# Odd (MLA) mixer: vector-engine work in place of GpSimd for weight splitting, key scaling and query rotation, and a different PSUM tag for the attention probability transposes

A Trainium2 kernel in Tile, reviewed for correctness before it was run.

## The reference

~~~python
import jax, jax.numpy as jnp
from jax import lax
import numpy as np
D_MODEL = 1024
BATCH = 1
SEQ = 512
DEPTH = 2
N_EVEN = (DEPTH + 1) // 2
N_ODD = DEPTH // 2
D_PLE = 256
D_FF = 2816
EPS = 1e-6
N_NORMS = 5
NEG_BIG = -1e30
F_MIN = 1e-6
LB_MAX = 0.999
A_HEADS = 8
A_HEAD_DIM = 64
A_WIDTH = A_HEADS * A_HEAD_DIM
A_CHUNK = 128
B_HEADS = 4
B_KEY_DIM = 128
B_VAL_DIM = 128
B_KW = B_HEADS * B_KEY_DIM
B_VW = B_HEADS * B_VAL_DIM
B_CHUNK = 64
EVEN_IN = 2 * A_WIDTH + 2 * B_KW + 2 * B_VW
EVEN_OUT = A_WIDTH + B_VW
C_HEADS = 8
C_NOPE = 128
C_ROPE = 64
C_V = 128
C_QK = C_NOPE + C_ROPE
Q_LORA = 384
KV_LORA = 256
ODD_IN = Q_LORA + KV_LORA + C_ROPE
ATTN_BLOCK = 128
ROPE_THETA = 10000.0
ATTN_SCALE = C_QK ** -0.5
kernel_name = "hybrid_gmlp_hgrn2_mla_macaron_trunk"
def rms_norm(x, g):
    x32 = x.astype(jnp.float32)
    y = x32 * lax.rsqrt(jnp.mean(x32 * x32, axis=-1, keepdims=True) + EPS)
    return (y * g.astype(jnp.float32)).astype(x.dtype)
def swiglu(h, w_gate, w_up, w_down):
    return (jax.nn.silu(h @ w_gate) * (h @ w_up)) @ w_down
def gmlp_spatial(u, v, v_norm, w_s, b_s):
    bsz, seq = u.shape[:2]
    n_chunks = seq // A_CHUNK
    v = rms_norm(v, v_norm)
    vc = v.reshape(bsz, n_chunks, A_CHUNK, A_HEADS, A_HEAD_DIM)
    causal = jnp.tril(jnp.ones((A_CHUNK, A_CHUNK), dtype=bool))
    w = jnp.where(causal[None], w_s, 0.0).astype(vc.dtype)
    mixed = jnp.einsum('hts,bcshd->bcthd', w, vc) + b_s.T[None, None, :, :, None].astype(vc.dtype)
    return u * mixed.reshape(bsz, seq, A_HEADS, A_HEAD_DIM)
def hgrn2_chunkwise(q, log_f, k, v):
    bsz, seq = q.shape[:2]
    n = seq // B_CHUNK
    def to_chunks(t):
        t = t.astype(jnp.float32).reshape(bsz, n, B_CHUNK, B_HEADS, t.shape[-1])
        return jnp.transpose(t, (1, 0, 3, 2, 4))
    qc, kc, vc = to_chunks(q), to_chunks(k), to_chunks(v)
    bc = jnp.cumsum(to_chunks(log_f), axis=3)
    causal = jnp.tril(jnp.ones((B_CHUNK, B_CHUNK), dtype=bool))[:, :, None]
    def step(state, xs):
        q_, k_, v_, b_ = xs
        diff = b_[:, :, :, None, :] - b_[:, :, None, :, :]
        decay = jnp.exp(jnp.where(causal, diff, NEG_BIG))
        scores = jnp.einsum('bhtd,bhtsd->bhts', q_, decay * k_[:, :, None, :, :])
        o = jnp.einsum('bhts,bhse->bhte', scores, v_)
        o = o + jnp.einsum('bhtd,bhde->bhte', q_ * jnp.exp(b_), state)
        b_last = b_[:, :, -1:, :]
        state = jnp.exp(b_last)[:, :, 0, :, None] * state + jnp.einsum(
            'bhsd,bhse->bhde', k_ * jnp.exp(b_last - b_), v_)
        return state, o
    state0 = jnp.zeros((bsz, B_HEADS, B_KEY_DIM, B_VAL_DIM), jnp.float32)
    _, oc = lax.scan(step, state0, (qc, kc, vc, bc))
    return jnp.transpose(oc, (1, 0, 3, 2, 4)).reshape(bsz, seq, B_HEADS, B_VAL_DIM)
def even_mixer(h, w_in, v_norm, w_s, b_s, lb, out_norm, w_out):
    bsz, seq, _ = h.shape
    z = h @ w_in
    a_u, a_v, b_q, b_f, b_i, b_g = jnp.split(
        z, [A_WIDTH, 2 * A_WIDTH, 2 * A_WIDTH + B_KW, 2 * A_WIDTH + 2 * B_KW,
            2 * A_WIDTH + 2 * B_KW + B_VW], axis=-1)
    a_u = jax.nn.gelu(a_u).reshape(bsz, seq, A_HEADS, A_HEAD_DIM)
    a_v = jax.nn.gelu(a_v).reshape(bsz, seq, A_HEADS, A_HEAD_DIM)
    a_out = gmlp_spatial(a_u, a_v, v_norm, w_s, b_s).reshape(bsz, seq, A_WIDTH)
    zf = b_f.astype(jnp.float32)
    f = lb + (1.0 - lb) * jax.nn.sigmoid(zf)
    log_f = jnp.log(jnp.maximum(f, F_MIN))
    k = 1.0 - f
    o = hgrn2_chunkwise(b_q.reshape(bsz, seq, B_HEADS, B_KEY_DIM),
                        log_f.reshape(bsz, seq, B_HEADS, B_KEY_DIM),
                        k.reshape(bsz, seq, B_HEADS, B_KEY_DIM),
                        b_i.reshape(bsz, seq, B_HEADS, B_VAL_DIM))
    o = rms_norm(o, out_norm).astype(h.dtype) * jax.nn.silu(b_g.reshape(bsz, seq, B_HEADS, B_VAL_DIM))
    mixed = jnp.concatenate([a_out, o.reshape(bsz, seq, B_VW)], axis=-1)
    return mixed @ w_out
def rotate_half(x, cos, sin):
    x1, x2 = jnp.split(x, 2, axis=-1)
    return jnp.concatenate([x1 * cos - x2 * sin, x2 * cos + x1 * sin], axis=-1).astype(x.dtype)
def mla_mixer(h, positions, w_in, q_a_norm, kv_a_norm, w_q_b, w_kv_b, q_norm, k_norm, w_out):
    bsz, seq, _ = h.shape
    z = h @ w_in
    c_q, c_kv, k_rope = jnp.split(z, [Q_LORA, Q_LORA + KV_LORA], axis=-1)
    q = (rms_norm(c_q, q_a_norm) @ w_q_b).reshape(bsz, seq, C_HEADS, C_QK)
    kv = (rms_norm(c_kv, kv_a_norm) @ w_kv_b).reshape(bsz, seq, C_HEADS, C_NOPE + C_V)
    k_nope, v = jnp.split(kv, [C_NOPE], axis=-1)
    k_rope = jnp.broadcast_to(k_rope[:, :, None, :], (bsz, seq, C_HEADS, C_ROPE))
    k = jnp.concatenate([k_nope, k_rope], axis=-1)
    q = rms_norm(q, q_norm)
    k = rms_norm(k, k_norm)
    inv_freq = ROPE_THETA ** (-jnp.arange(0, C_ROPE, 2, dtype=jnp.float32) / C_ROPE)
    ang = positions.astype(jnp.float32)[..., None] * inv_freq
    cos = jnp.cos(ang)[:, :, None, :]
    sin = jnp.sin(ang)[:, :, None, :]
    q = jnp.concatenate([q[..., :C_NOPE], rotate_half(q[..., C_NOPE:], cos, sin)], axis=-1)
    k = jnp.concatenate([k[..., :C_NOPE], rotate_half(k[..., C_NOPE:], cos, sin)], axis=-1)
    q = jnp.transpose(q, (0, 2, 1, 3))
    k = jnp.transpose(k, (0, 2, 1, 3))
    v = jnp.transpose(v, (0, 2, 1, 3))
    n_blocks = seq // ATTN_BLOCK
    q_blocks = jnp.transpose(q.reshape(bsz, C_HEADS, n_blocks, ATTN_BLOCK, C_QK), (2, 0, 1, 3, 4))
    key_pos = jnp.arange(seq)
    def attend(args):
        qb, start = args
        s = jnp.einsum('bhqd,bhkd->bhqk', qb, k).astype(jnp.float32) * ATTN_SCALE
        q_pos = start + jnp.arange(ATTN_BLOCK)
        s = jnp.where(key_pos[None, :] <= q_pos[:, None], s, NEG_BIG)
        pr = jax.nn.softmax(s, axis=-1).astype(v.dtype)
        return jnp.einsum('bhqk,bhkd->bhqd', pr, v)
    out = lax.map(attend, (q_blocks, jnp.arange(n_blocks) * ATTN_BLOCK))
    out = jnp.transpose(out, (1, 0, 3, 2, 4)).reshape(bsz, seq, C_HEADS * C_V)
    return out @ w_out
def per_layer_embedding(h, p_i, w_gate, w_proj, post_norm):
    return rms_norm(jax.nn.sigmoid(h @ w_gate) * (p_i @ w_proj), post_norm)
def setup_inputs(seed: int = 0) -> dict:
    key = jax.random.key(seed)
    ks = jax.random.split(key, 32)
    f32 = jnp.float32
    def nrm(k, shape, fan_in):
        return jax.random.normal(k, shape, f32) * (fan_in ** -0.5)
    def gain(k, shape):
        return 1.0 + 0.02 * jax.random.normal(k, shape, f32)
    x = jax.random.normal(ks[0], (BATCH, SEQ, D_MODEL), f32)
    p = jax.random.normal(ks[1], (DEPTH, BATCH, SEQ, D_PLE), f32)
    offset = jax.random.randint(ks[2], (BATCH, 1), 0, 1024, dtype=jnp.int32)
    positions = offset + jnp.arange(SEQ, dtype=jnp.int32)[None, :]
    return {
        'x': x,
        'p': p,
        'positions': positions,
        'norm_gains': gain(ks[3], (DEPTH, N_NORMS, D_MODEL)),
        'ffn_w_gate': nrm(ks[4], (DEPTH, 2, D_MODEL, D_FF), D_MODEL),
        'ffn_w_up': nrm(ks[5], (DEPTH, 2, D_MODEL, D_FF), D_MODEL),
        'ffn_w_down': nrm(ks[6], (DEPTH, 2, D_FF, D_MODEL), D_FF),
        'ple_w_gate': nrm(ks[7], (DEPTH, D_MODEL, D_MODEL), D_MODEL),
        'ple_w_proj': nrm(ks[8], (DEPTH, D_PLE, D_MODEL), D_PLE),
        'even_w_in': nrm(ks[9], (N_EVEN, D_MODEL, EVEN_IN), D_MODEL),
        'gmlp_v_norm': gain(ks[10], (N_EVEN, A_HEADS, A_HEAD_DIM)),
        'gmlp_w_s': nrm(ks[11], (N_EVEN, A_HEADS, A_CHUNK, A_CHUNK), A_CHUNK),
        'gmlp_b_s': 1.0 + 0.01 * jax.random.normal(ks[12], (N_EVEN, A_HEADS, A_CHUNK), f32),
        'hgrn_lb_raw': 0.5 * jax.random.normal(ks[13], (N_EVEN, B_KW), f32),
        'hgrn_out_norm': gain(ks[14], (N_EVEN, B_VAL_DIM)),
        'even_w_out': nrm(ks[15], (N_EVEN, EVEN_OUT, D_MODEL), EVEN_OUT),
        'mla_w_in': nrm(ks[16], (N_ODD, D_MODEL, ODD_IN), D_MODEL),
        'mla_q_a_norm': gain(ks[17], (N_ODD, Q_LORA)),
        'mla_kv_a_norm': gain(ks[18], (N_ODD, KV_LORA)),
        'mla_w_q_b': nrm(ks[19], (N_ODD, Q_LORA, C_HEADS * C_QK), Q_LORA),
        'mla_w_kv_b': nrm(ks[20], (N_ODD, KV_LORA, C_HEADS * (C_NOPE + C_V)), KV_LORA),
        'mla_q_norm': gain(ks[21], (N_ODD, C_QK)),
        'mla_k_norm': gain(ks[22], (N_ODD, C_QK)),
        'mla_w_out': nrm(ks[23], (N_ODD, C_HEADS * C_V, D_MODEL), C_HEADS * C_V),
    }
def reference(x, p, positions, norm_gains, ffn_w_gate, ffn_w_up, ffn_w_down,
              ple_w_gate, ple_w_proj, even_w_in, gmlp_v_norm, gmlp_w_s, gmlp_b_s,
              hgrn_lb_raw, hgrn_out_norm, even_w_out, mla_w_in, mla_q_a_norm,
              mla_kv_a_norm, mla_w_q_b, mla_w_kv_b, mla_q_norm, mla_k_norm, mla_w_out):
    lb_sm = jax.nn.softmax(hgrn_lb_raw.astype(jnp.float32), axis=0)
    lower_bounds = jnp.clip(jnp.cumsum(lb_sm, axis=0) - lb_sm[0], 0.0, LB_MAX)
    for i in range(DEPTH):
        g = norm_gains[i]
        x = x + 0.5 * swiglu(rms_norm(x, g[0]), ffn_w_gate[i, 0], ffn_w_up[i, 0], ffn_w_down[i, 0])
        h = rms_norm(x, g[1])
        j = i // 2
        if i % 2 == 0:
            m = even_mixer(h, even_w_in[j], gmlp_v_norm[j], gmlp_w_s[j], gmlp_b_s[j],
                           lower_bounds[j], hgrn_out_norm[j], even_w_out[j])
        else:
            m = mla_mixer(h, positions, mla_w_in[j], mla_q_a_norm[j], mla_kv_a_norm[j],
                          mla_w_q_b[j], mla_w_kv_b[j], mla_q_norm[j], mla_k_norm[j], mla_w_out[j])
        x = x + m
        x = x + 0.5 * swiglu(rms_norm(x, g[2]), ffn_w_gate[i, 1], ffn_w_up[i, 1], ffn_w_down[i, 1])
        x = x + per_layer_embedding(rms_norm(x, g[3]), p[i], ple_w_gate[i], ple_w_proj[i], g[4])
    return x
_drawn_inputs = setup_inputs
def setup_inputs(seed=0):
    import zlib
    import numpy as np
    out = dict(_drawn_inputs(seed))
    spreads = {}
    factors = {'gmlp_v_norm': 8.0,
     'gmlp_b_s': 8.0,
     'hgrn_out_norm': 8.0,
     'mla_q_a_norm': 8.0,
     'mla_kv_a_norm': 8.0,
     'mla_q_norm': 8.0,
     'mla_k_norm': 8.0}
    for name, (base, spread) in spreads.items():
        noise = np.random.default_rng([zlib.crc32(name.encode()), seed]).standard_normal(out[name].shape)
        drawn = base * np.exp(spread * noise) if base else spread * noise
        out[name] = __import__('jax').numpy.asarray(drawn.astype(out[name].dtype))
    for name, factor in factors.items():
        out[name] = (out[name] * factor).astype(out[name].dtype)
    return out
~~~

## The kernel before

This version passed the check below.

Parts that the change does not touch are left out, as marked.

~~~python
from contextlib import ExitStack
from itertools import chain, cycle
import concourse.bass as bass
import concourse.tile as tile
from concourse import mybir
from concourse._compat import with_exitstack
F32 = mybir.dt.float32
F32R = mybir.dt.float32r
I32 = mybir.dt.int32
AF = mybir.ActivationFunctionType
ALU = mybir.AluOpType
P = 128
T = 512
TB = T // P
DM = 1024
KD = DM // P
DFF = 2816
KF = DFF // P
DEPTH = 2
EPS = 1e-6
F_MIN = 1e-6
LB_MAX = 0.999
NEG_BIG = -1e30
SCALE = 192.0 ** -0.5
CW = 1024
C_ID, C_BASE, C_LEV, C_NEG, C_ONE, C_INV, C_END = 0, 128, 256, 576, 704, 705, 737
LEVELS = (4, 8, 16, 32, 64)
S_GAIN, S_LB, S_ON, S_VN, S_QA, S_KVA, S_QN, S_KN, S_QR, S_KR, S_BS, S_END = (
# ... lines 29 to 41 left out
class Net:
    def __init__(self, ctx, tc, a, out):
        self.tc, self.nc, self.a, self.out = tc, tc.nc, a, out
        pool = lambda name, bufs, **kw: ctx.enter_context(tc.tile_pool(name=name, bufs=bufs, **kw))
# ... lines 46 to 60 left out
    def ps(self):
        return self.ps_p.tile([P, T], F32, tag="ps", name=self.name("ps"))
    def pb(self):
        return self.ps_p.tile([P, T], F32, tag="pb", name=self.name("pb"))
    def big(self, dt=F32):
        return self.big_p.tile([P, T], dt, tag="big", name=self.name("big"))
    def tmp(self):
        return self.tmp_p.tile([P, T], F32, tag="tmp", name=self.name("tmp"))
    def small(self):
        return self.sm_p.tile([P, P], F32, tag="sm", name=self.name("sm"))
    def tiny(self, n, dt=F32):
        return self.sm_p.tile([P, 32], dt, tag="ty", name=self.name("ty"), bufs=40)[:, :n]
    def weights(self, src, total, unit, keep=False, step=CW, eng=None):
        nc = self.nc
        per = step // unit * unit
        for c0 in range(0, total, per):
            n = min(per, total - c0)
            raw = self.raw_p.tile([P, CW], F32, tag="raw", name=self.name("raw"))
            nc.sync.dma_start(out=raw[:, :n], in_=src[:, c0:c0 + n])
            for u in range(0, n, unit):
                w = min(unit, n - u)
                h = self.big(F32R) if keep else self.wsp.tile([P, T], F32R, tag="wh", name=self.name("wh"))
                l = self.big(F32R) if keep else self.wsp.tile([P, T], F32R, tag="wl", name=self.name("wl"))
                h, l = h[:, :w], l[:, :w]
                self.cut(h, l, raw[:, u:u + w], eng or next(self.cutters))
                yield h, l, w
    def cut(self, h, l, src, eng=None):
        self.nc.scalar.copy(out=h, in_=src)
        (eng or self.nc.vector).tensor_tensor(out=l, in0=src, in1=h.bitcast(F32), op=ALU.subtract)
    def cut_scaled(self, h, l, src, g):
        self.nc.scalar.activation(out=h, in_=src, func=AF.Copy, scale=g)
        self.nc.vector.scalar_tensor_tensor(
            out=l, in0=src, scalar=g, in1=h.bitcast(F32), op0=ALU.mult, op1=ALU.subtract)
    def mm3(self, ps, wh, wl, xh, xl, first, last):
        mm = self.nc.tensor.matmul
        mm(ps, wh, xh, start=first, stop=False)
        mm(ps, wh, xl, start=False, stop=False)
        mm(ps, wl, xh, start=False, stop=last)
    def feat(self, src, x):
        ps = self.ps()
        nk, k = len(x), 0
        for wh, wl, w in self.weights(src, nk * P, T):
            for j in range(0, w, P):
                s = slice(j, j + P)
                self.mm3(ps, wh[:, s], wl[:, s], x[k][0], x[k][1], k == 0, k == nk - 1)
                k += 1
        return ps
    def feats(self, ws, x, pss, t):
        held = [[] for _ in ws]
        for k in range(KD):
            for w, ps, h in zip(ws, pss, held):
                if k % 4 == 0:
                    h[:] = next(w)[:2]
                s = slice(k % 4 * P, (k % 4 + 1) * P)
                self.mm3(ps[:, t], h[0][:, s], h[1][:, s], x[k][0][:, t], x[k][1][:, t], k == 0, k == KD - 1)
            yield
    def tok_steps(self, src, x, width, pss):
        nk, k = len(x), 0
        for wh, wl, w in self.weights(src, nk * width, T // width * width):
            for j in range(0, w, width):
                for tb, o in enumerate(pss):
                    self.mm3t(o, x[k], tb, wh[:, j:j + width], wl[:, j:j + width], k == 0, k == nk - 1)
                k += 1
                yield
    def mm3t(self, o, x, tb, wh, wl, first, last):
        mm, t = self.nc.tensor.matmul, slice(tb * P, (tb + 1) * P)
        mm(o, x[0][:, t], wh, start=first, stop=False)
        mm(o, x[0][:, t], wl, start=False, stop=False)
        mm(o, x[1][:, t], wh, start=False, stop=last)
    def tok_blocks(self, src, x, width):
        nk = len(x)
        ws = []
        for wh, wl, w in self.weights(src, nk * width, T // width * width, eng=self.nc.gpsimd):
            ws += [(wh[:, j:j + width], wl[:, j:j + width]) for j in range(0, w, width)]
        for tb in range(TB):
            o = self.ps()[:, :width]
            for k in range(nk):
                self.mm3t(o, x[k], tb, *ws[k], k == 0, k == nk - 1)
            yield o
    def rsqrt(self, v, n):
        for y in self.rsqrt_steps(v, n):
            pass
        return y
    def rsqrt_steps(self, v, n):
        nc = self.nc
        y = self.tiny(n)
        yi = self.tiny(n, I32)
        a = self.tiny(n)
        nc.vector.tensor_scalar(out=yi, in0=v.bitcast(I32), scalar1=1, scalar2=None, op0=ALU.logical_shift_right)
        nc.vector.tensor_scalar(out=y.bitcast(I32), in0=yi, scalar1=-1.0, scalar2=float(0x5F3759DF), op0=ALU.mult, op1=ALU.add)
        V = nc.vector
        b = self.tiny(n)
        V.tensor_tensor(out=a, in0=y, in1=y, op=ALU.mult)
        V.tensor_tensor(out=a, in0=a, in1=v, op=ALU.mult)
        yield y
        V.scalar_tensor_tensor(out=b, in0=a, scalar=-10.0 / 3.0, in1=a, op0=ALU.add, op1=ALU.mult)
        V.scalar_tensor_tensor(out=y, in0=b, scalar=5.0, in1=y, op0=ALU.add, op1=ALU.mult)
        yield y
        V.tensor_tensor(out=a, in0=y, in1=y, op=ALU.mult)
        V.scalar_tensor_tensor(out=a, in0=a, scalar=-27.0 / 1024.0, in1=v, op0=ALU.mult, op1=ALU.mult)
        yield y
        V.scalar_tensor_tensor(out=y, in0=a, scalar=9.0 / 16.0, in1=y, op0=ALU.add, op1=ALU.mult)
        yield y
    def sums(self, sqs):
        ps = self.pb()
        for i, sq in enumerate(sqs):
            for tb in range(TB):
                c = i * TB + tb
                self.nc.tensor.matmul(ps[:, c:c + 1], sq[:, tb * P:(tb + 1) * P], self.ones, start=True, stop=True)
        return ps[:, :TB * len(sqs)]
    def spread(self, r, c0):
        ps = self.pb()
        for tb in range(TB):
            self.nc.tensor.transpose(
                out=ps[:, tb * P:(tb + 1) * P], in_=r[:, c0 + tb:c0 + tb + 1].to_broadcast([P, P]), identity=self.ident)
        return ps
    def norm_of(self, acc, d):
# ... lines 178 to 181 left out
    def along(self, r):
        rb = self.rb_p.tile([P, T], F32, tag="rb", name=self.name("rb"))
        self.nc.scalar.copy(out=rb, in_=self.spread(r, 0))
        return rb
    def start_stage(self, g):
        self.g = g
        self.acc = self.rb_p.tile([P, T], F32, tag="acc", name=self.name("acc"))
# ... lines 189 to 192 left out
    def done(self, k, t=slice(0, T), later=False):
# ... lines 194 to 197 left out
        if not later:
            self.add_sq(self.acc[:, t], self.x[k][:, t], k == 0, k == KD - 1)
    def add_sq(self, acc, src, first, last):
        nc = self.nc
        if first:
            nc.scalar.activation(out=acc, in_=src, func=AF.Square)
        else:
            sq = self.tmp()[:, :src.shape[1]]
            nc.scalar.activation(out=sq, in_=src, func=AF.Square)
            nc.vector.tensor_tensor(out=acc, in0=acc, in1=sq, op=ALU.add)
    def normed(self, k, rb):
# ... lines 209 to 215 left out
    def combine(self, ns):
        V = self.nc.vector
# ... lines 218 to 245 left out
    def quarters(self, src):
        nc, V = self.nc, self.nc.vector
        raws = [self.raw_p.tile([P, CW], F32, tag="raw", name=self.name("raw")) for _ in range(2)]
        for n, raw in enumerate(raws):
            nc.sync.dma_start(out=raw, in_=src[:, n * CW:(n + 1) * CW])
        w11, w12, w22, w21 = (raws[n // 2][:, n % 2 * T:(n % 2 + 1) * T] for n in range(4))
        t1, t2, t3, t4 = (self.tmp() for _ in range(4))
# ... lines 253 to 257 left out
    def seven(self, ws):
        nc, V = self.nc, self.nc.vector
        H = T // 2
# ... lines 261 to 264 left out
        def product(bank, x, w):
            new = bank not in banks
            if new:
                banks[bank] = (self.ps if bank in "xw" else self.pb)()[:, :H]
            h = self.wsp.tile([P, T], F32R, tag="wh", name=self.name("wh"))
            l = self.wsp.tile([P, T], F32R, tag="wl", name=self.name("wl"))
# ... lines 271 to 296 left out
    def ffn(self, i, f, g_next, embedding=False, tail=None, first=None):
        nc, a = self.nc, self.a
        V = nc.vector
# ... lines 300 to 315 left out
        if first:
            first(0)
        pss = [self.ps(), self.ps(), self.pb(), self.pb()]
        srcs = [w[0, 0], w[0, 1], w[1, 0], w[1, 1]]
        r = rb = None
# ... lines 321 to 326 left out
        if tail is None:
            for k, _ in enumerate(self.feats([self.weights(s, DM, T, step=T) for s in srcs], x, pss, slice(0, T))):
                if first and k + 1 < KD:
                    first(k + 1)
                norm(k, KD - 2 if first else 1)
        else:
            held = [list(self.weights(s, DM, T, keep=True)) for s in srcs]
            next(tail)
            for n, t in enumerate((slice(0, T // 2), slice(T // 2, T))):
# ... lines 336 to 389 left out
        for m in range(3):
            pss.append(self.ps())
            early.append(self.weights(a["w_dn"][i, f, m][:, k0 * P:], (KF - k0) * P, T))
            wh, wl, _ = next(early[m])
            for k in range(4):
                s = slice(k * P, (k + 1) * P)
                self.mm3(pss[m], wh[:, s], wl[:, s], *act[k0 + k], k == 0, False)
        for m in range(3):
            wh, wl, _ = next(early[m])
            for k in range(2):
                s = slice(k * P, (k + 1) * P)
                self.mm3(pss[m], wh[:, s], wl[:, s], *act[k0 + 4 + k], False, k == 1)
        for m in range(KD):
            if embedding and m == KD - 1:
# ... lines 404 to 408 left out
    def project_out(self, w, mixed, g_next, early):
        self.start_stage(g_next)
        group = 3
        pss, held = [], []
        def part(m, k0, k1, wh, wl):
            for k in range(k0, k1):
                s = slice(k % 4 * P, (k % 4 + 1) * P)
                self.mm3(pss[m], wh[:, s], wl[:, s], *mixed[k], k == 0, k == KD - 1)
        ws = [self.weights(w[m], DM, T) for m in range(group)]
        for m in range(group):
            pss.append(self.ps())
# ... lines 420 to 431 left out
    def ple(self, i, g_next):
        nc, a = self.nc, self.a
        V = nc.vector
        H = T // 2
# ... lines 436 to 439 left out
        def projected(half, m):
            t = slice(half * H, (half + 1) * H)
            ps = self.pb()
            if half == 1 and m == KD - 2:
                wh, wl = kept.pop("p")
            else:
                wh, wl, _ = next(wpp[half])
                if m == KD - 2:
                    kept["p"] = wh, wl
            for e in range(2):
                o = ps[:, e * H:(e + 1) * H]
                for k in range(2):
                    s = slice((e * 2 + k) * P, (e * 2 + k + 1) * P)
                    self.mm3(o, wh[:, s], wl[:, s], pt[k][0][:, t], pt[k][1][:, t], k == 0, k == 1)
            return ps
        def gated(half, m, e, ps):
# ... lines 456 to 458 left out
            if half == 0 and m == KD - 2:
                kept[e] = list(self.weights(a["w_pg"][i, m + e], DM, T, keep=True))
            for wh, wl, w in kept[e] if m == KD - 2 else self.weights(a["w_pg"][i, m + e], DM, T):
                for j in range(0, w, P):
                    self.mm3(o, wh[:, j:j + P], wl[:, j:j + P], x[k][0][:, t], x[k][1][:, t], k == 0, k == KD - 1)
                    k += 1
        def evacuate(half, m, pps, gps):
            t = self.tmp()
            r2 = rb[:, half * H:(half + 1) * H].unsqueeze(1).to_broadcast([P, 2, H])
            V.tensor_tensor(out=two(t), in0=two(gps), in1=r2, op=ALU.mult)
            nc.scalar.activation(out=t, in_=t, func=AF.Sigmoid)
            y = self.big()
            V.tensor_tensor(out=y, in0=pps, in1=t, op=ALU.mult)
            start = accs[half] is None
            if start:
                accs[half] = self.big()
            self.add_sq(accs[half], y, start, False)
            ys[half][m] = y
        def finish(half, m, pps):
            gps = self.ps()
            y, acc = self.big(), accs[half]
            ys[half][m] = y
            for e in range(2):
# ... lines 482 to 485 left out
                nc.scalar.activation(out=t, in_=t, func=AF.Sigmoid)
                V.tensor_tensor(out=y[:, u], in0=pps[:, u], in1=t, op=ALU.mult)
                if e:
                    V.tensor_tensor(out=acc[:, :H], in0=acc[:, :H], in1=acc[:, H:], op=ALU.add)
                self.add_sq(acc[:, :H], y[:, u], False, True)
        def tail(half):
            acc = accs[half]
            t = slice(half * H, (half + 1) * H)
            ps = self.pb()
            for tb in range(2):
                nc.tensor.matmul(ps[:, tb:tb + 1], acc[:, tb * P:(tb + 1) * P], self.ones, start=True, stop=True)
# ... lines 497 to 504 left out
            yield
            rb2 = self.pb()
            for tb in range(2):
                nc.tensor.transpose(
                    out=rb2[:, tb * P:(tb + 1) * P], in_=r[:, tb:tb + 1].to_broadcast([P, P]), identity=self.ident)
            if g_next is not None and half == 0:
                self.start_stage(g_next)
            for m in range(0, KD, 2):
                y = ys[half][m]
                if alone:
                    V.tensor_tensor(out=two(y), in0=two(y), in1=rb2[:, :H].unsqueeze(1).to_broadcast([P, 2, H]), op=ALU.mult)
                for e in range(2):
                    o = y[:, e * H:(e + 1) * H]
# ... lines 518 to 520 left out
                xt = self.x_all[:, m * T:(m + 2) * T].rearrange("p (m t) -> p m t", m=2)[:, :, t]
                eng = nc.gpsimd if m % 4 == 0 else V
                eng.tensor_tensor(out=xt, in0=xt, in1=two(y), op=ALU.add)
                if g_next is None:
# ... lines 525 to 554 left out
    def even(self, j, g_next):
# ... lines 556 to 568 left out
        V, S = nc.vector, nc.scalar
# ... lines 570 to 592 left out
        def spatial_values():
            for e in range(2):
                wT = self.tmp()
                nc.sync.dma_start(out=wT, in_=a["w_s"][j][:, e * T:(e + 1) * T])
                wm = self.big()
                nc.gpsimd.affine_select(
                    out=wm, in_=wT, pattern=[[0, 4], [1, P]], compare_op=ALU.is_ge, fill=0.0, base=0, channel_multiplier=-1)
                ws.append(wm)
# ... lines 601 to 612 left out
            for tb, t in enumerate(av):
                t3 = t.rearrange("p (h d) -> p h d", d=64)
                V.tensor_tensor(out=t3, in0=t3, in1=rv[:, 8 * tb:8 * tb + 8].unsqueeze(2).to_broadcast([P, 8, 64]), op=ALU.mult)
        us = {}
        def spatial_gate(m):
# ... lines 618 to 622 left out
        def spatial(m):
            u = us.pop(m)
            ps = self.pb()
            for c in range(TB):
                for e in range(2):
# ... lines 628 to 633 left out
            V.scalar_tensor_tensor(
                out=t.rearrange("p (c t) -> p c t", t=P), in0=ps.rearrange("p (c t) -> p c t", t=P),
                scalar=par[:, S_VN + m:S_VN + m + 1], in1=bs.unsqueeze(1).to_broadcast([P, TB, P]), op0=ALU.mult, op1=ALU.add)
            V.tensor_tensor(out=t, in0=t, in1=u, op=ALU.mult)
            hh, ll = self.big(F32R), self.big(F32R)
# ... lines 639 to 662 left out
        def advance(us):
            nonlocal budget
            budget += us
            while budget > 0 and side:
                g = side.pop(0)
                cost = next(g, None)
                if cost is not None:
                    side.append(g)
                    budget -= cost
        self.share(V, nc.gpsimd)
        ps0, ps1 = self.feat(col(12), x), self.feat(col(8), x)
        r = self.norm_of(self.acc, DM)
# ... lines 675 to 714 left out
    def hgrn_head(self, f, k, q, v, h, outs):
        nc = self.nc
        V, G = nc.vector, nc.gpsimd
# ... lines 718 to 729 left out
        qb4, kb4, qc4, kc4 = by4(qb), by4(kb), by4(qc), by4(kc)
        def mul(e, o, x, y):
            e.tensor_tensor(out=o, in0=x, in1=y, op=ALU.mult)
        mul(V, qb4[:, :, 0], q4[:, :, 0], ra)
        V.tensor_copy(out=qb4[:, :, 1], in_=q4[:, :, 1])
        mul(V, qb4[:, :, 2], q4[:, :, 2], f4[:, :, 2])
        mul(V, qb4[:, :, 3], q4[:, :, 3], s23)
        mul(V, kb4[:, :, 0], k4[:, :, 0], f4[:, :, 1])
        V.tensor_copy(out=kb4[:, :, 1], in_=k4[:, :, 1])
        mul(V, kb4[:, :, 2], k4[:, :, 2], ra2)
        mul(V, kb4[:, :, 3], k4[:, :, 3], rs23)
        mul(V, qc4[:, :, 0], q4[:, :, 0], f4[:, :, 0])
        mul(V, qc4[:, :, 1], q4[:, :, 1], p01)
        mul(V, qc4[:, :, 2], qb4[:, :, 2], p01)
        mul(V, qc4[:, :, 3], qb4[:, :, 3], p01)
        mul(G, kc4[:, :, 0], kb4[:, :, 0], s23)
        mul(G, kc4[:, :, 1], k4[:, :, 1], s23)
        mul(G, kc4[:, :, 2], k4[:, :, 2], f4[:, :, 3])
        V.tensor_copy(out=kc4[:, :, 3], in_=k4[:, :, 3])
        yield 3.0
        ps = self.pb()
        for c in range(TB):
            t = slice(c * P, (c + 1) * P)
            nc.tensor.matmul(ps[:, t], kb[:, t], qb[:, t], start=True, stop=True)
        byc = lambda t: t.rearrange("p (c t) -> p c t", c=TB)
        mask = self.cst[:, C_BASE:C_BASE + P].unsqueeze(1).to_broadcast([P, TB, P])
        V.tensor_tensor(out=byc(sT), in0=byc(ps), in1=mask, op=ALU.mult)
        yield 1.0
        tt = t4
        for li, b in enumerate(LEVELS):
            ps = self.pb()
            n2 = T // (2 * b)
            halves = lambda t: t.rearrange("p (n s b) -> p n s b", s=2, b=b)
# ... lines 763 to 767 left out
            V.copy_predicated(
                out=sT.rearrange("p (c n s b) -> p c n s b", c=TB, s=2, b=b)[:, :, :, 1, :],
                mask=mask.unsqueeze(1).to_broadcast([P, TB, 64 // b, b]),
                data=ps[:, :256].rearrange("p (c n b) -> p c n b", c=TB, b=b))
            t2 = tt[:, :2 * n2].rearrange("p (n s) -> p n s", s=2)
            qr, kl = halves(qc)[:, :, 1, :], halves(kc)[:, :, 0, :]
            V.tensor_tensor(out=qr, in0=qr, in1=t2[:, :, 0:1].to_broadcast([P, n2, b]), op=ALU.mult)
            V.tensor_tensor(out=kl, in0=kl, in1=t2[:, :, 1:2].to_broadcast([P, n2, b]), op=ALU.mult)
            nt = self.small()
            V.tensor_tensor(out=nt[:, :n2], in0=t2[:, :, 0], in1=t2[:, :, 1], op=ALU.mult)
            tt = nt
            yield 1.2
        while len(v) < TB:
            yield 0.5
        ps = self.pb()
        for c in range(TB - 1):
            nc.tensor.transpose(out=ps[:, c * P:(c + 1) * P], in_=kc[:, c * P:(c + 1) * P], identity=self.ident)
# ... lines 785 to 787 left out
        states, sts = [], self.big()
        ps = self.pb()
        for c in range(TB - 1):
            t = slice(c * P, (c + 1) * P)
# ... lines 792 to 801 left out
        yield 0.7
        ps = self.pb()
        for c in range(TB):
            t = slice(c * P, (c + 1) * P)
# ... lines 806 to 812 left out
    def rope_tables(self):
        nc = self.nc
        V = nc.vector
# ... lines 816 to 826 left out
        part, cnt, frac, turns, low = (self.small() for _ in range(5))
        def whole(out, src, scale, unit):
            V.tensor_scalar(out=out, in0=src, scalar1=scale, scalar2=big * unit, op0=ALU.mult, op1=ALU.add)
            V.tensor_scalar(out=out, in0=out, scalar1=-big * unit, scalar2=None, op0=ALU.add)
        for n_part, shift in enumerate((20, 8, -4)):
# ... lines 832 to 859 left out
        for ti, (nm, col) in enumerate((("q", S_QR), ("k", S_KR))):
            for half in range(2):
                g = self.par[:, col + 32 * half:col + 32 * (half + 1)].unsqueeze(1).to_broadcast([P, TB, 32])
                for fi, (fn, tab) in enumerate((("c", cos), ("s", sin))):
                    o = tabs[ti][:, (2 * half + fi) * n:(2 * half + fi + 1) * n]
                    V.tensor_tensor(
                        out=o.rearrange("p (b j) -> p b j", j=32), in0=tab.rearrange("p (b j) -> p b j", j=32), in1=g, op=ALU.mult)
                    self.rt[nm, half, fn] = o
    def rotate(self, V, out, src, nm, nh):
        def tab(half, fn):
            t = self.rt[nm, half, fn].rearrange("p (b j) -> p b j", j=32)
            return t.unsqueeze(2).to_broadcast([P, TB, nh, 32])
        buf = lambda: self.tmp()[:, :TB * nh * 32].rearrange("p (b h j) -> p b h j", h=nh, j=32)
        x1, x2, o1, o2 = src[:, :, :, :32], src[:, :, :, 32:], out[:, :, :, :32], out[:, :, :, 32:]
        t = buf()
        V.tensor_tensor(out=o1, in0=x1, in1=tab(0, "c"), op=ALU.mult)
# ... lines 876 to 881 left out
    def odd(self, j, g_next):
        nc, a, par = self.nc, self.a, self.par
        V, S, G = nc.vector, nc.scalar, nc.gpsimd
        X = mybir.AxisListType.X
        self.rope_tables()
        x = self.xs
        mul = lambda e, o, x, y: e.tensor_tensor(out=o, in0=x, in1=y, op=ALU.mult)
        def latent(m0, n, col):
            parts, acc = [], self.big()
# ... lines 891 to 900 left out
        k = 0
        for wh, wl, w in self.weights(a["w_kr"][j], KD * 64, T):
            for e in range(0, w, 64):
                self.mm3(ps[:64, :], wh[:, e:e + 64], wl[:, e:e + 64], x[k][0], x[k][1], k == 0, k == KD - 1)
                k += 1
        krf = self.tmp()[:64, :]
# ... lines 907 to 909 left out
        sf, sf2, r12 = self.tiny(8), self.tiny(8), self.tiny(TB)
        mul(V, r12, r1, r1)
        for n, d in ((0, 256), (1, 384)):
            u = slice(n * TB, (n + 1) * TB)
# ... lines 914 to 916 left out
        for n in range(2):
            u = slice(n * TB, (n + 1) * TB)
            mul(V, sf[:, u], rr[:, u], r1)
        sf2 = self.tiny(8)
        mul(V, sf2, sf, sf)
        skv, sq_, skv2, sq2_ = sf[:, :TB], sf[:, TB:], sf2[:, :TB], sf2[:, TB:]
        krot = self.big()[:, :TB * 64]
        krot3 = krot.rearrange("p (b j) -> p b j", j=64)
        ssr = self.tiny(TB)
        def rotary_key():
            ps = self.pb()[:, :TB * 64]
            for tb in range(TB):
                nc.tensor.transpose(out=ps[:, tb * 64:(tb + 1) * 64], in_=krf[:, tb * P:(tb + 1) * P], identity=self.ident[:64, :64])
            kr = self.tmp()[:, :TB * 64]
            kr3 = kr.rearrange("p (b j) -> p b j", j=64)
            mul(V, kr3, ps.rearrange("p (b j) -> p b j", j=64), r1.unsqueeze(2).to_broadcast([P, TB, 64]))
            sq = self.tmp()[:, :TB * 64]
            S.activation(out=sq, in_=kr, func=AF.Square)
            V.tensor_reduce(out=ssr, in_=sq.rearrange("p (b j) -> p b j", j=64), axis=X, op=ALU.add)
            self.rotate(V, krot.rearrange("p (b h j) -> p b h j", h=1, j=64), kr.rearrange("p (b h j) -> p b h j", h=1, j=64), "k", 1)
        kT, krT = [None] * 8, [None] * 4
        vt = [[None] * 2 for _ in range(TB)]
        ks = {}
        def keys(c):
            vv = self.tiny(16)
            v3 = vv.rearrange("p (b h) -> p b h", h=4)
            rn = self.tiny(16)
            kn = []
            for tb, ps in enumerate(self.tok_blocks(a["w_kb"][j, c], ckv, T)):
                t = self.big()
                S.copy(out=t, in_=ps)
                sq = self.tmp()
                S.activation(out=sq, in_=ps, func=AF.Square)
                V.tensor_reduce(out=v3[:, tb, :], in_=sq.rearrange("p (h d) -> p h d", d=P), axis=X, op=ALU.add)
                kn.append(t)
            if c == 0:
                rotary_key()
            col = lambda t: t.unsqueeze(2).to_broadcast([P, TB, 4])
            mul(V, v3, v3, col(skv2))
            V.tensor_tensor(out=v3, in0=v3, in1=col(ssr), op=ALU.add)
            V.tensor_scalar(out=vv, in0=vv, scalar1=1.0 / 192, scalar2=EPS, op0=ALU.mult, op1=ALU.add)
            rk = self.rsqrt(vv, 16)
            mul(V, rn.rearrange("p (b h) -> p b h", h=4), rk.rearrange("p (b h) -> p b h", h=4), col(skv))
            krs = []
            for tb in range(TB):
                k3 = kn[tb].rearrange("p (h d) -> p h d", d=P)
                mul(V, k3, k3, rn[:, 4 * tb:4 * tb + 4].unsqueeze(2).to_broadcast([P, 4, P]))
                kr = self.big()[:, :256]
                mul(G, kr.rearrange("p (h j) -> p h j", j=64), krot3[:, tb:tb + 1, :].to_broadcast([P, 4, 64]),
                    rk[:, 4 * tb:4 * tb + 4].unsqueeze(2).to_broadcast([P, 4, 64]))
                krs.append(kr)
            ks[c] = kn, krs
        def turn_keys(c):
            kn, krs = ks.pop(c)
            for e in range(4):
                ps = self.ps()
                for tb in range(TB):
                    nc.tensor.transpose(out=ps[:, tb * P:(tb + 1) * P], in_=kn[tb][:, e * P:(e + 1) * P], identity=self.ident)
                kT[4 * c + e] = self.big()
                S.activation(out=kT[4 * c + e], in_=ps, func=AF.Copy, scale=par[:, S_KN:S_KN + 1])
            for e in range(2):
                ps = self.ps()
                for tb in range(TB):
                    nc.tensor.transpose(out=ps[:, tb * P:(tb + 1) * P], in_=krs[tb][:, e * P:(e + 1) * P], identity=self.ident)
                krT[2 * c + e] = self.big()
                V.tensor_copy(out=krT[2 * c + e], in_=ps)
        def values(c):
            for tb, ps in enumerate(self.tok_blocks(a["w_kb"][j, 2 + c], ckv, T)):
                t = self.big()
                S.activation(out=t, in_=ps, func=AF.Copy, scale=skv[:, tb:tb + 1])
                vt[tb][c] = t
        heads = [None] * 4
        def queries(c):
            vv = self.tiny(8)
            v3 = vv.rearrange("p (b h) -> p b h", h=2)
            qr, qo = self.big(), self.big()
            qn = []
            for tb, ps in enumerate(self.tok_blocks(a["w_qb"][j, c], cq, 384)):
                t = self.big()[:, :256]
                S.copy(out=t, in_=ps[:, :256])
                V.tensor_copy(out=qr[:, tb * P:(tb + 1) * P], in_=ps[:, 256:])
                s2 = self.tmp()[:, :384]
                S.activation(out=s2, in_=ps, func=AF.Square)
                V.tensor_reduce(out=v3[:, tb, :], in_=s2[:, :256].rearrange("p (h d) -> p h d", d=P), axis=X, op=ALU.add)
                v2 = self.tiny(2)
                V.tensor_reduce(out=v2, in_=s2[:, 256:].rearrange("p (h d) -> p h d", d=64), axis=X, op=ALU.add)
                V.tensor_tensor(out=v3[:, tb, :], in0=v3[:, tb, :], in1=v2, op=ALU.add)
                qn.append(t)
                yield True
            self.rotate(G, qo.rearrange("p (b h j) -> p b h j", h=2, j=64), qr.rearrange("p (b h j) -> p b h j", h=2, j=64), "q", 2)
            col = lambda t: t.unsqueeze(2).to_broadcast([P, TB, 2])
            mul(V, v3, v3, col(sq2_))
            V.tensor_scalar(out=vv, in0=vv, scalar1=1.0 / 192, scalar2=EPS, op0=ALU.mult, op1=ALU.add)
            steps, rq = self.rsqrt_steps(vv, 8), None
            yield True
            qT, qz = [self.big() for _ in range(2)], pads[c % 2]
            for e in range(2):
                ps = self.ps()
                for tb in range(TB):
                    nc.tensor.transpose(out=ps[:, tb * P:(tb + 1) * P], in_=qn[tb][:, e * P:(e + 1) * P], identity=self.ident)
                S.activation(out=qT[e], in_=ps, func=AF.Copy, scale=par[:, S_QN:S_QN + 1])
                rq = next(steps, rq)
                rq = next(steps, rq)
                if e == 0:
                    yield True
            ps = self.ps()
            for tb in range(TB):
                nc.tensor.transpose(out=ps[:, tb * P:(tb + 1) * P], in_=qo[:, tb * P:(tb + 1) * P], identity=self.ident)
            for e in range(2):
                u = slice(64 * e, 64 * e + 64)
                V.tensor_copy(out=qz[e][u, :], in_=ps[u, :])
            r3 = rq.rearrange("p (b h) -> p b h", h=2)
            mul(V, r3, r3, col(sq_))
            V.tensor_scalar(out=rq, in0=rq, scalar1=SCALE, scalar2=None, op0=ALU.mult)
            nq = self.tiny(8)
            V.tensor_scalar(out=nq, in0=rq, scalar1=-1.0, scalar2=None, op0=ALU.mult)
            heads[c] = qT, qz, rq, nq
        def score(h, i):
            e2 = h % 2
            qT, qz, rq, nq = heads[h // 2]
            n = (i + 1) * P
            t = slice(i * P, n)
            ps = self.pb()
            nc.tensor.matmul(ps[:, :n], qT[e2][:, t], kT[h][:, :n], start=True, stop=False)
            nc.tensor.matmul(ps[:, :n], qz[e2][:, t], krT[h // 2][:, :n], start=False, stop=True)
            V.tensor_tensor(out=ps[:, t], in0=ps[:, t], in1=self.cst[:, C_NEG:C_NEG + P], op=ALU.add)
            k = 2 * i + e2
            mx, den = self.tiny(1), self.tiny(1)
            V.tensor_reduce(out=mx, in_=ps[:, :n], axis=X, op=ALU.max)
            mul(V, mx, mx, nq[:, k:k + 1])
            pr = self.big()
            S.activation(out=pr[:, :n], in_=ps[:, :n], func=AF.Exp, bias=mx, scale=rq[:, k:k + 1], accum_out=den)
            V.reciprocal(out=den, in_=den)
            V.tensor_scalar(out=pr[:, :n], in0=pr[:, :n], scalar1=den, scalar2=None, op0=ALU.mult)
            return pr
        pads = [[self.big() for _ in range(2)] for _ in range(2)]
        for two in pads:
            for e in range(2):
                G.memset(two[e][64 - 64 * e:128 - 64 * e, :], 0.0)
        keys(0)
        values(0)
        keys(1)
        values(1)
        q0 = queries(0)
        for _ in range(5):
            next(q0)
        turn_keys(0)
        turn_keys(1)
        for _ in q0:
            pass
        outs = []
        todo = [(h, i) for h in range(8) for i in range(TB)]
        ahead = 3
        fill = chain(queries(1), queries(2), queries(3))
        out_steps = self.project_out(a["w_mo"][j], outs, g_next, 6)
        prs = [score(*z) for z in todo[:ahead]]
        for _ in range(3):
            next(fill)
        for z, (h, i) in enumerate(todo):
            if i == 0:
                ops = self.ps()
            c4, e4 = h // 4, h % 4
            n, pr = (i + 1) * P, prs[z]
            pps = self.pb()
            for jj in range(i + 1):
                nc.tensor.transpose(out=pps[:, jj * P:(jj + 1) * P], in_=pr[:, jj * P:(jj + 1) * P], identity=self.ident)
            pT = self.big()
            S.copy(out=pT[:, :n], in_=pps[:, :n])
            if next(fill, None) is None and z in (20, 22, 24, 28, 29, 30):
                next(out_steps)
            if z + ahead < len(todo):
                prs.append(score(*todo[z + ahead]))
            for jj in range(i + 1):
                nc.tensor.matmul(
                    ops[:, i * P:n], vt[jj][c4][:, e4 * P:(e4 + 1) * P], pT[:, jj * P:(jj + 1) * P], start=jj == 0, stop=jj == i)
            if i == TB - 1:
                hh, ll = self.big(F32R), self.big(F32R)
                self.cut(hh, ll, ops)
                outs.append((hh, ll))
        for _ in out_steps:
            pass
    def run(self):
        nc, a = self.nc, self.a
        par = self.one.tile([P, S_END], F32, tag="par", name="par")
        cst = self.one.tile([P, C_END], F32, tag="cst", name="cst")
        self.par, self.cst = par, cst
        self.x_all = self.one.tile([P, KD * T], F32, tag="x", name="x")
        self.x = [self.x_all[:, k * T:(k + 1) * T] for k in range(KD)]
        self.ident = cst[:, C_ID:C_ID + P]
        self.ones = cst[:, C_ONE:C_ONE + 1]
        ready = self.tiny(1)
        nc.vector.memset(ready, 0.0)
        nc.scalar.activation(out=ready, in_=ready, func=AF.Silu)
        self.start_stage(0)
        nc.sync.dma_start(out=par[:, :S_LB], in_=a["par"][:, :S_LB])
        def first(k):
            nc.sync.dma_start(out=self.x[k], in_=a["x"][k * P:(k + 1) * P, :])
            self.done(k, later=True)
            if k > 1:
                self.add_sq(self.acc, self.x[k - 2], k == 2, False)
# ... lines 1117 to 1212 left out
def kernel(**inputs):
# ... lines 1214 to 1218 left out
    aps = {
        k: nc.dram_tensor(f"in_{k}", v.shape, mybir.dt.from_np(v.dtype), kind="ExternalInput").ap()
        for k, v in arrays.items()
    }
    out = nc.dram_tensor("out_xT", (DM, T), F32, kind="ExternalOutput").ap()
# ... lines 1224 to 1228 left out
~~~

## The change

The change takes the elementwise GpSimd work out of the attention layer. The weight split in `tok_blocks` follows the normal cutter rotation, and the rotary-key scaling and the query rotation run on the vector engine, which is faster for two-input operations. In the attention loop the transposed probabilities take their PSUM tile from the `ps` tag. That leaves the `pb` tag to the score tiles, so that scores computed ahead do not wait for the transposes.

~~~diff
--- before.py
+++ after.py
@@ -129,9 +129,9 @@
         mm(o, x[1][:, t], wh, start=False, stop=last)
     def tok_blocks(self, src, x, width):
         nk = len(x)
         ws = []
-        for wh, wl, w in self.weights(src, nk * width, T // width * width, eng=self.nc.gpsimd):
+        for wh, wl, w in self.weights(src, nk * width, T // width * width):
             ws += [(wh[:, j:j + width], wl[:, j:j + width]) for j in range(0, w, width)]
         for tb in range(TB):
             o = self.ps()[:, :width]
             for k in range(nk):
@@ -961,9 +961,9 @@
             for tb in range(TB):
                 k3 = kn[tb].rearrange("p (h d) -> p h d", d=P)
                 mul(V, k3, k3, rn[:, 4 * tb:4 * tb + 4].unsqueeze(2).to_broadcast([P, 4, P]))
                 kr = self.big()[:, :256]
-                mul(G, kr.rearrange("p (h j) -> p h j", j=64), krot3[:, tb:tb + 1, :].to_broadcast([P, 4, 64]),
+                mul(V, kr.rearrange("p (h j) -> p h j", j=64), krot3[:, tb:tb + 1, :].to_broadcast([P, 4, 64]),
                     rk[:, 4 * tb:4 * tb + 4].unsqueeze(2).to_broadcast([P, 4, 64]))
                 krs.append(kr)
             ks[c] = kn, krs
         def turn_keys(c):
@@ -1002,9 +1002,9 @@
                 V.tensor_reduce(out=v2, in_=s2[:, 256:].rearrange("p (h d) -> p h d", d=64), axis=X, op=ALU.add)
                 V.tensor_tensor(out=v3[:, tb, :], in0=v3[:, tb, :], in1=v2, op=ALU.add)
                 qn.append(t)
                 yield True
-            self.rotate(G, qo.rearrange("p (b h j) -> p b h j", h=2, j=64), qr.rearrange("p (b h j) -> p b h j", h=2, j=64), "q", 2)
+            self.rotate(V, qo.rearrange("p (b h j) -> p b h j", h=2, j=64), qr.rearrange("p (b h j) -> p b h j", h=2, j=64), "q", 2)
             col = lambda t: t.unsqueeze(2).to_broadcast([P, TB, 2])
             mul(V, v3, v3, col(sq2_))
             V.tensor_scalar(out=vv, in0=vv, scalar1=1.0 / 192, scalar2=EPS, op0=ALU.mult, op1=ALU.add)
             steps, rq = self.rsqrt_steps(vv, 8), None
@@ -1076,9 +1076,9 @@
             if i == 0:
                 ops = self.ps()
             c4, e4 = h // 4, h % 4
             n, pr = (i + 1) * P, prs[z]
-            pps = self.pb()
+            pps = self.ps()
             for jj in range(i + 1):
                 nc.tensor.transpose(out=pps[:, jj * P:(jj + 1) * P], in_=pr[:, jj * P:(jj + 1) * P], identity=self.ident)
             pT = self.big()
             S.copy(out=pT[:, :n], in_=pps[:, :n])
~~~

## The check

The check is the build for the chip, then a run in the instruction-level simulator with its race detector on. The run must end, and the outputs must be finite and agree with the reference within bounds. The ways it can end:

A. it passes
B. a data race: two accesses to the same memory (SBUF, PSUM or DRAM) that nothing orders, a PSUM bank conflict among them
C. a semaphore race: a wait that different increments can meet, or an increment or clear that is not ordered with a wait and can change what the wait sees
D. deadlock or hang: instructions wait on each other for ever, whether the build finds the cycle, the simulator stops, or the run times out
E. NaN or inf turns up in an output or on the way
F. wrong values: finite, but they differ from the reference by more than the check allows
G. a read of memory that was never written or still holds another tile's data, or an access out of bounds
H. the build refuses the kernel: no space, an operand or instruction that the hardware rules do not allow, or a check of the builder such as low-precision accumulation
I. the chip stops the program with an error

## The review, before the run

**PSUM slots in the attention loop (least trust).** `ps()` and `pb()` both allocate `[P, T]` F32 from `ps_p`, under tags "ps" and "pb", with no `bufs` argument. Each tile is 512 fp32, one 2 KiB bank, and the Trainium skill's PSUM page gives eight banks. Two tags with the same pool `bufs` therefore have at most four slots each. The old code already needed four "ps" tiles at once (three in `project_out`, plus `ops`), so the number is four.

Long-lived "ps" tiles during the loop:
- `ops = self.ps()` is taken once per head. It is written from i = 0 to i = 3 and freed only after `self.cut(hh, ll, ops)`.
- `project_out` has `group = 3` and `pss.append(self.ps())` per m. Each tile accumulates with `k == 0` as start and `k == KD - 1` as stop. Step k = 7 needs `outs[7]`, which exists only after z = 31, so all three stay open until the loop ends.

The fill generator yields 18 times. Three are taken before the loop and fifteen at z = 0..14, and z = 15 exhausts it. The projection steps then run at z = 20, 22, 24, 28, 29, 30. The body of that generator is partly hidden. Six steps and `group = 3` fit one pass opening three tiles on k = 0..3 and a second pass continuing them.

Trace of first writes under "ps" after the change:
- z = 20: `pps`, pss[0], ops(h=5). z = 21 holds pss[0], ops and `pps`, three in all.
- z = 22: pss[1] is opened. z = 23 holds pss[0], pss[1], ops and `pps`, exactly four.
- z = 24: `pps`, then pss[2] once a slot frees, then ops(h=6) after `S.copy` frees `pps`. Now pss[0..2] and ops hold all four slots.
- z = 25: `pps = self.ps()` needs a fifth. ops(h=6) cannot be released until the products of z = 25..27 and the cut, and those need `pT`, which is copied from this very `pps`. The pss tiles wait for head 7, which is later still. The wait is a cycle.

If the hidden code opened the projection tiles only in the steps at z = 28, 29, 30, the same count is reached at z = 31: pss[0..2], ops(h=7) and `pps`. Reordering does not help, because tiles of one tag take slots in code order and the cycle is one of data dependence. In the old code `pps` came from "pb", whose other users at that point are short-lived score tiles, so it always got a slot.

**Earlier trips.** While `fill` runs, "ps" holds ops, one `pps` and a short-lived query tile. That fits four.

**"pb" side.** `score` tiles are released after the Exp. Losing `pps` from this tag only lowers the pressure.

**Weight split.** `eng or next(self.cutters)` is the default path that `self.weights(a["w_kr"][j], ...)` already uses in the same layer. The subtraction, dtypes and `wh`/`wl` tiles are unchanged.

**Key scaling and rotation on V.** The operands are SBUF tiles at partition 0, with the same shapes and broadcasts. `rotate` takes its engine as a parameter and already runs on V in `rotary_key`. No two-input instruction mixes start quadrants.

**Races and semaphores.** All ordering is Tile's, and nothing here sets it by hand. The transposes write `pps[:, :n]` and the copy reads exactly `:n`, so no unwritten PSUM is read.

**Numerics.** The same arithmetic runs on another engine, with no precision change that matters.

**Accumulation flags.** `pps` occupies a whole bank, so its transposes cannot clear bits of an open projection or `ops` group.

The remaining doubt is the unseen pool line and `project_out` body. A fifth "ps" bank would break the eight-bank budget while the two tags share one count.

Chances: A 5%, B 1%, C 0.5%, D 90%, E 0.5%, F 1%, G 0.5%, H 1%, I 0.5%.
Forecast: D.

## The result

The version deadlocked.

~~~text
DeadlockException: Deadlock detected!
Tile ps_3657_16954 (needed by I-16955, InstMatmult from kernel.py::1082) is waiting for a slot of tag 'ps' of pool 'ps' (bufs=4); all of that tag's slots are held by ps_3614_16799, ps_3630_16856, ps_3646_16917, ps_3649_16922.
Tile wh_3717_17186 (needed by I-17188, InstTensorCopy from kernel.py::88) is waiting for a slot of tag 'wh' of pool 'wsp' (bufs=5); all of that tag's slots are held by wh_3680_17026, wh_3688_17054, wh_3692_17072, wh_3708_17143, wh_3710_17159.
Tile raw_3758_17368 (needed by I-17369, InstDMACopy from kernel.py::79) is waiting for a slot of tag 'raw' of pool 'raw' (bufs=5); all of that tag's slots are held by raw_3716_17184, raw_3725_17227, raw_3734_17270, raw_3743_17313, raw_3755_17359.
If the tiles on a line above must be live at the same time, raise bufs= for their tag or give some of them another tag.
  line 1224, in kernel: with tile.TileContext(nc) as tc:
~~~

## The repair

A later version passed the same check. Against the failing version:

~~~diff
--- before.py
+++ after.py
@@ -1071,19 +1071,19 @@
         out_steps = self.project_out(a["w_mo"][j], outs, g_next, 6)
         prs = [score(*z) for z in todo[:ahead]]
         for _ in range(3):
             next(fill)
         for z, (h, i) in enumerate(todo):
             if i == 0:
                 ops = self.ps()
             c4, e4 = h // 4, h % 4
             n, pr = (i + 1) * P, prs[z]
-            pps = self.ps()
+            pps = self.ps() if z < 20 else self.pb()
             for jj in range(i + 1):
                 nc.tensor.transpose(out=pps[:, jj * P:(jj + 1) * P], in_=pr[:, jj * P:(jj + 1) * P], identity=self.ident)
             pT = self.big()
             S.copy(out=pT[:, :n], in_=pps[:, :n])
             if next(fill, None) is None and z in (20, 22, 24, 28, 29, 30):
                 next(out_steps)
             if z + ahead < len(todo):
                 prs.append(score(*todo[z + ahead]))
             for jj in range(i + 1):
~~~

## Why

**The fault.** The line is `pps = self.ps()` in the attention loop. It puts the transposed probabilities under the tag that also holds the per-head accumulator `ops` and the three open projection tiles of `project_out`. The message gives that tag `bufs=4`. The loop now needs five.

**Who the tiles are.** Line 1082 is the transpose into `pps`, so the waiter `ps_3657_16954` is a `pps`. The first number in a tile name counts names.
- A trip from z = 20 on draws `pps`, `pT` and, while `z + ahead < len(todo)` holds, four names in `score` (`pb`, `mx`, `den`, `pr`).
- A trip with i == 0 adds `ops`, and one with i == 3 adds `hh` and `ll`.
- A step that opens a projection tile draws that tile and then, by inference, `raw`, `wh` and `wl`.

With `next(out_steps)` at z = 20, 22 and 24 the numbers fit exactly:
- 3614 is pss[0] at z = 20, and 3630 is pss[1] at z = 22, 16 names later.
- 3646 is `ops` of head 6, taken at z = 24, again 16 names later.
- 3647 is `pps` and 3648 is `pT` of z = 24. 3649 is pss[2], opened in that trip's step.
- 3650 to 3652 are its weights and 3653 to 3656 are `score`. 3657 is `pps` of z = 25.

The second numbers agree. After 16922 for pss[2] come its weights and twelve matmuls for k = 0..3, one `score`, and the product of z = 24 as 16953. Tile 16954 and I-16955 follow.

**The cycle.** All four holders are first written before I-16955 in code order, so the waiter stands behind them.
- `ops` of head 6 is released only after `self.cut(hh, ll, ops)` at z = 27. That needs the product of z = 25, which reads `pT`, which is copied from the waiting `pps`.
- pss[0..2] close only at `k == KD - 1`, which reads `mixed[7]`. That is `outs[7]`, appended at z = 31.

No holder can be released until the waiter has been written.

**The other two lines of the message.** Every `wh` and `raw` tile they name is numbered above 3657, so all come later in code order. Continuing the count, 3680, 3688 and 3692 fall in the steps at z = 28, 29 and 30. They appear to be weights whose readers are stalled behind the same point. The repair touches neither tag and the check passed, so they are consequences.

**The repair.** `pps = self.ps() if z < 20 else self.pb()` is the only changed line.
- From z = 20, when the first projection tile opens, to the end of the loop "ps" has to hold at most pss[0..2] and one `ops` at once, which is four. The `pps` tiles go back to "pb", where the passing version had all of them.
- Before z = 20 no projection tile is open. "ps" holds `ops`, a `pps` and short-lived query tiles, and the passing run shows that this fits.

This cures the fault, since peak demand really falls from five to four. By the count, five are first needed at z = 25, so a somewhat later switch might also fit; that was not run.

**Not involved.** The new cutter choice in `tok_blocks`, the key scaling on `V` and `self.rotate(V, ...)` stay unchanged in the version that passed.

**Not settled.** The body of `project_out` is partly left out, so its steps are read from the numbers. The slot count of "pb" is not printed.

## On a chip

The build refuses the kernel, so no program reaches a chip. The cycle is real under four slots for this tag, as the code and the message show, and if such waits were emitted the engines would hang; the Trainium skill's "Debugging Trainium Hangs" page names an unsatisfiable set of dependencies as a cause of kernel hangs.

## The review in hindsight

The review named the cause and the letter. The deciding step was to list which "ps" tiles live long and then follow their first writes trip by trip: "Now pss[0..2] and ops hold all four slots", followed by "z = 25: `pps = self.ps()` needs a fifth." The names in the message, counted out, give the same four holders and the same trip.

Two inferences carried it, and both held. The limit of four came from eight PSUM banks shared by two tags of one pool, and the message prints `bufs=4`. The opening of one projection tile in each of the steps at z = 20, 22 and 24 was read from `group = 3` and the list of z values. The review also worked out one other schedule, with the tiles opened at z = 28, 29 and 30, and reached the same count there, so the forecast did not rest on a single guess about the hidden body.

The review also cleared the engine moves and the weight split, and the repaired version keeps them and passes.

## What to carry to other kernels

When a tile moves to another tag, list every tile of the new tag that stays open across loop trips and add the moved tile at the worst trip, not at the first one. Accumulators that close only after a later trip's result count for the whole stretch in between. If none of the tiles that hold the slots can close until the moved tile has been written, one slot too few is a deadlock and not a delay. When the message lists several waiting tags, take the earliest waiter in code order first, because here the later lines vanished with it.
